# A change to a kernel

A Trainium2 kernel in raw Bass. Each change is traced through the code before it is run; then its result is given, and at the end why.

## The inputs

From the reference program:

~~~python
D_MODEL = 1024
BATCH = 1
SEQ = 256
DEPTH = 2
N_MIXERS = 3
N_HEADS = 8
HEAD_DIM = D_MODEL // N_HEADS
ROT_DIM = HEAD_DIM // 4
ROPE_THETA = 500000.0
MOBA_BLOCK = 256
MOBA_TOPK = 3
Q_CHUNK = 16
POOL_WINDOWS = (2, 4, 8, 16)
N_POOL_GROUPS = len(POOL_WINDOWS)
POOL_GROUP_DIM = D_MODEL // N_POOL_GROUPS
CONV_WIDTH = 3
D_FF = 4 * D_MODEL
NORM_EPS = 1e-6
NEG_INF = -1e30
DEPTH_2 = 1
N_MEM = 256
SSD_EXPAND = 2
D_INNER = SSD_EXPAND * D_MODEL
SSD_HEAD_DIM = 64
SSD_HEADS = D_INNER // SSD_HEAD_DIM
SSD_GROUPS = 4
SSD_STATE = 128
CONV_WIDTH_2 = 4
SSD_CHUNK = 128
XBC_DIM = D_INNER + 2 * SSD_GROUPS * SSD_STATE
MLA_HEADS = 16
QK_NOPE_DIM = 64
QK_ROPE_DIM = 32
QK_HEAD_DIM = QK_NOPE_DIM + QK_ROPE_DIM
V_HEAD_DIM = 64
Q_LORA_RANK = 384
KV_LORA_RANK = 256
ROPE_THETA_2 = 10000.0
Q_BLOCK = 128
XA_HEADS = 4
XA_HEAD_DIM = D_MODEL // XA_HEADS
N_EXPERT_GROUPS = 4
EXPERTS_PER_GROUP = 8
N_EXPERTS = N_EXPERT_GROUPS * EXPERTS_PER_GROUP
TOP_K = 2
D_EXPERT = 256
def setup_inputs(seed=0):
    out = dict(first_inputs(seed))
    for name, value in second_inputs(seed + 1).items():
        if name != "x":
            out[name + "_2"] = value
    return out
def setup_inputs(seed=0):
    import zlib
    import numpy as np
    out = dict(_drawn_inputs(seed))
    spreads = {}
    factors = {'conv_b_2': 2.972,
     'ssd_norm_2': 3.568,
     'q_a_norm_2': 5.51,
     'kv_a_norm_2': 8.0,
     'norm_xattn_2': 8.0,
     'norm_mem_2': 8.0,
     'norm_moe_2': 3.189,
     'b_router_group_2': 6.037,
     'b_router_expert_2': 7.08,
     'norm_final_2': 2.809}
    for name, (base, spread) in spreads.items():
        noise = np.random.default_rng([zlib.crc32(name.encode()), seed]).standard_normal(out[name].shape)
        drawn = base * np.exp(spread * noise) if base else spread * noise
        out[name] = jnp.asarray(drawn.astype(out[name].dtype))
    for name, factor in factors.items():
        out[name] = (out[name] * factor).astype(out[name].dtype)
    return out
~~~

## The kernel

This version passes the check below. Parts that the changes do not touch are left out, as marked.

~~~python
import math
from contextlib import ExitStack
import numpy as np
import concourse.bass as bass
from concourse import mybir
F32 = mybir.dt.float32
F32R = mybir.dt.float32r
BF16 = mybir.dt.bfloat16
I32 = mybir.dt.int32
ALU = mybir.AluOpType
ACT = mybir.ActivationFunctionType
AX_X = mybir.AxisListType.X
P = 128
TOK = 256
TB = TOK // P
D = 1024
KT = D // P
# ... lines 18 to 22 left out
FC = DFF // TOK
# ... lines 24 to 30 left out
XBC = DIN + 2 * NG * NST
MH, QK, NOPE, VH = 16, 96, 64, 64
QLR, KLR = 384, 256
XH = 4
# ... lines 35 to 47 left out
C_ID, C_ONE, C_MASK, C_CAP, C_INVF, C_IOTA, C_ROW, C_N = 0, 128, 256, 640, 768, 769, 801, 802
# ... lines 49 to 73 left out
A_MERGE, A_QH, A_KH, A_VH = 2048, 4096, 8192, 18432
# ... lines 75 to 77 left out
A_LATE = 4096
A_OUT, A_ROWS, A_POS = 12288, 14336, 14592
# ... lines 80 to 123 left out
class Counts:
# ... lines 125 to 129 left out
    def load(self, key, freed_by=None, kind=None):
# ... lines 131 to 137 left out
    def fill(self, bank, *key, units=None):
        self.bank_fills[bank] += 1
        if units is None:
            self.bank_signals[bank] += 1
        self.fills[key] = (bank, self.bank_fills[bank], units or self.bank_signals[bank], units is not None)
    def done(self, key, halves=2):
# ... lines 144 to 147 left out
    def attention(self, at):
        for i in range(at.heads + at.o_lag):
# ... lines 150 to 155 left out
            if n >= 0 and n % at.pair == 0:
                self.fill(at.o_banks[n // at.pair % len(at.o_banks)], "O", at.first + n)
    def mlp(self, i):
        self.fill(2, "norm", 2 * i + 1)
# ... lines 160 to 166 left out
        self.fill_each(stage + "y", 4, (4, 5, 6, 7), lambda j: self.done(last, 1 + j // 2))
def plan():
    c = Counts()
# ... lines 170 to 176 stand in the diff
    for j in range(8):
        c.fill(j % 2, "qk", j, units=c.done(("qkv", j)))
    c.fill_each("v1", 4, (6, 7), lambda j: c.done(("qkv", 8 + j)))
# ... lines 180 to 184 left out
    c.fill(3, "norm", 2)
# ... lines 186 to 260 left out
def build_two_blocks(nc, a, out):
    c = plan()
    W, FILL, SPLIT = c.loads, c.fills, c.split
    with ExitStack() as ctx:
# ... lines 265 to 269 left out
        consts = sb("consts_sb", [P, C_N])
# ... lines 271 to 282 left out
        std = sb("std", [P, 3, TOK])
        std_col = sb("std_col", [P, 2, TB])
        gain_both = sb("gain_both", [P, KT])
        smax = sb("smax", [P, 3, 2])
        ssum = sb("ssum", [P, 3, 2])
        srec = sb("srec", [P, 3, 2])
        rope_a = sb("rope_a", [P, 2, TOK])
        rope_b = sb("rope_b", [P, 2, TOK])
# ... lines 291 to 297 left out
        zeros = sb("zeros", [P, 512], BF16)
        eps_col = sb("eps_col", [P, 3])
# ... lines 300 to 303 left out
        with nc.sbuf_tensor("arena", [P, ARENA], F32) as arena:
# ... lines 305 to 311 left out
        psum = ctx.enter_context(nc.psum_tensor("psum", [P, 8, 512], F32))
# ... lines 313 to 315 left out
        xh = x_parts[:, 0:KT * TOK].rearrange("p (k t) -> p k t", k=KT)
        xl = x_parts[:, KT * TOK:].rearrange("p (k t) -> p k t", k=KT)
# ... lines 318 to 321 left out
        ident, ones = consts[:, C_ID:C_ID + P], consts[:, C_ONE:C_ONE + P]
# ... lines 323 to 333 left out
        pos_i = arena[:, A_POS:A_POS + TOK].bitcast(I32)
        dtt = arena[0:SH, A_DT:A_DT + 4 * TOK].rearrange("p (a t) -> p a t", a=4)
        merged = at(A_MERGE, KT, TOK)
# ... lines 337 to 341 left out
        qk = at(A_QK, 2 * H1, TOK)
# ... lines 343 to 362 left out
        sq_late = at(A_LATE, KT, TOK)
        xin = at(A_OUT, TB, D)
        mem_in = at(A_MIN, TB, D)
        gain_ones = at(A_GAINS, KT, P)
        UNIT_ORDER = units_in_order()
# ... lines 368 to 380 left out
            return i, src, *(t.rearrange("p (g n) -> p g n", g=2) for t in (high, low))
        rope_raw = sq[0:2 * ROT].rearrange("p k t -> p (k t)")[:, 0:4 * TOK].rearrange("p (b h t) -> p b h t", b=2, h=2)
        gain_pk = gain_both
# ... lines 384 to 389 stand in the diff
        sort = hid_parts[:, 1024:].rearrange("p (b j) -> p b j", b=TB)
        cols_by_place = moe_cols[:].rearrange("p (s k j) -> p s k j", s=2, k=KT)
        xe = x_parts[:].rearrange("p (b s k t) -> p b s k t", b=2, s=2, k=KT)
        acts = hid_parts[:, 0:1024].rearrange("p (b s k t) -> p b s k t", b=2, s=2, k=2)
        y_rows = sq[:].rearrange("p k t -> p (k t)").rearrange("p (b d) -> p b d", b=2)
        y_back = results[:, 0:4 * D].rearrange("p (c b d) -> p c b d", c=2, b=TB)
        y_sum = results[:, 4 * D:6 * D].rearrange("p (b d) -> p b d", b=TB)
        final_row = results[:, 6 * D:7 * D]
        before = cb_sb[:, 0:P]
        before_bits, ones_bits = (cb_sb[:, P + 64 * i:P + 64 * (i + 1)].bitcast(BF16) for i in range(2))
        mask_bits = kpe[:, 192:224].bitcast(BF16).rearrange("p (b e) -> p b e", b=TB)
        full = [sem(f"full{b}") for b in range(8)]
        made = [sem(f"made{b}") for b in range(8)]
        w_in = [sem(f"w_in{s}") for s in range(SLOTS)]
        s = {n: sem(n) for n in (
            "const_in", "const_rest", "first_rows_in", "more_rows_in", "x_in", "mem_in", "band_in", "pos_in", "par_in", "router_in", "zeros_set",
# ... lines 406 to 408 left out
            "silu_done", "act_done", "act_full", "act_high", "act_low", "y_copied", "final_sums", "final_root",
            "final_ready", "before_ready", "nat_copied",
            "sq_ready", "xn_ready", "dve_step", "att_max", "exp_done", "p_ready", "rope_done", "gains_set", "gated_folded", "queries_roped", "queries_moved0", "queries_moved1", "hid_ready",
# ... lines 412 to 418 stand in the diff
        down_in = [sem(f"down_in{i}") for i in range(2)]
        y_stored = [sem(f"y_stored{i}") for i in range(2)]
        def bank(b):
            return psum[:, b, :]
        def bank2(b):
            return psum[:, b, :].rearrange("p (m t) -> p m t", m=2)
# ... lines 425 to 427 left out
        NORM = {
            0: (x, KT, "norm_mix", 0, None, "xT"),
# ... lines 430 to 434 left out
            "raw": (x, KT, None, 0, None, "mlp1y"),
# ... lines 436 to 440 left out
        SPLIT_NORMS = [0, 1, 2, 3, "raw", 5, "merged", 8, 14]
        PLACE = {"merged": merged, 8: mem}
        PARTS = {n: (mem_high, mem_low) for n in (1, 3, "raw", 8)}
        DIRECT = (0, 1, 2, 3, "raw")
        PARTS["merged"] = tuple(moe_cols[:, (2 + i) * KT * TOK:(3 + i) * KT * TOK].rearrange("p (k t) -> p k t", k=KT)
                                for i in range(2))
        for g in range(NG):
# ... lines 448 to 454 stand in the diff
            total += KT if n == "merged" else 0 if n == 4 else NORM[n][1]
            pieces += len(PIECES.get(n, ()))
        FOLDED = [1, 3, 8, 14]
        def gain_of(n, k):
            return gain_both[:, k:k + 1] if n == "raw" else col(NORM[n][2], NORM[n][3] + k)
        def norms_before(n):
            return [m for m in SPLIT_NORMS if m != "merged" and m not in DIRECT].index(n)
# ... lines 462 to 504 left out
        def half_pieces(n, half):
            stage = SPLIT[n][0][0]
            _, src, high, low = half_views(n, half)
# ... lines 508 to 520 left out
        def _(sp):
            def rows_of(w, n):
                return w.rearrange("(k p) n -> p k n", p=P)[:, :, n]
            def wait_free(freed):
# ... lines 525 to 528 left out
                else:
                    b, _, n, _ = FILL[freed]
                    sp.wait_ge(full[b], n)
# ... lines 532 to 537 left out
            sp.dma_start(consts[:, 0:C_ONE], a["consts"][:, 0:C_ONE]).then_inc(s["const_in"], 16)
            x_rows = a["x"].rearrange("a (b p) d -> p (a b) d", p=P)
            sp.dma_start(xin, x_rows).then_inc(s["x_in"], 16)
            wq = a["attn_w_qkv"][0]
            load("qkv", 0, rows_of(wq, slice(0, TOK)), TOK)
            sp.dma_start(consts[:, C_ONE:C_N], a["consts"][:, C_ONE:C_N]).then_inc(s["const_rest"], 16)
            sp.dma_start(pos_i[0:64, :], a["positions"].to_broadcast([64, TOK])).then_inc(s["pos_in"], 16)
            sp.dma_start(pos_i[64:P, :], a["positions_2"].to_broadcast([64, TOK])).then_inc(s["pos_in"], 16)
# ... lines 546 to 557 left out
            def mlp_loads(i):
# ... lines 559 to 561 left out
                def up_down(it, n, parts=(0, 1), first=False):
                    for half in parts:
                        n0 = (2 * n - 1 + half) if n else 0
                        slot, _, freed = W[stage, n0]
# ... lines 566 to 579 left out
                slot, _, freed = W[stage, 2 * FC - 1]
# ... lines 581 to 604 left out
            b, _, n_o, _ = FILL["O", H1 + MH + XH - 1]
            sp.wait_ge(full[b], n_o)
            sp.dma_start(gain_pk[:], a["norm_moe_2"].rearrange("o (p k) -> p (o k)", p=P)).then_inc(s["gain_in"], 16)
            sp.dma_start(iota_row, a["consts"][:, C_N:]).then_inc(s["gain_in"], 16)
# ... lines 609 to 642 left out
            sp.dma_start(final_row, a["norm_final_2"].rearrange("(o d) -> o d", o=1).to_broadcast([P, D])).then_inc(
# ... lines 644 to 651 left out
        def _(pe):
            def open_bank(*key):
                b, n, _, _ = FILL[key]
                if n > 1:
                    pe.wait_ge(made[b], n - 1)
                return b
            def wait_made(*key):
                b, n, _, _ = FILL[key]
                pe.wait_ge(made[b], n)
            def weights(stage, j, k, n):
                slot, no, _ = W[stage, j]
                pe.wait_ge(w_in[slot], 16 * no)
                return ring[:, slot, 0:k * n].rearrange("p (k n) -> p k n", k=k)
            def norm_sum(n, squares=sq):
                tiles = NORM[n][1]
                b = open_bank("norm", n)
                for piece, (k0, k1) in enumerate(PIECES[n]):
                    pe.wait_ge(s["sq_ready"], SQ_NO[n] + piece + 1)
                    for k in range(k0, k1):
                        mm = pe.matmul(bank(b)[:, 0:TOK], ones, squares[:, k, :], start=(k == 0), stop=(k == tiles - 1))
                mm.then_inc(full[b], 1)
            def folded_sum(n, squares):
# ... lines 674 to 686 stand in the diff
                        mm = pe.matmul(bank2(b)[p0:p0 + width, m, :], w[:, k, c0:c0 + width], src[:, k, :],
                                       start=(k == 0), stop=(k == kt - 1))
                return mm
            BOTH = ((0, 0, P), (0, P, P))
            def project(stage, j, key, src, parts=BOTH, n=TOK):
                b = open_bank(*key)
                w = weights(stage, j, KT, n)
                product(b, w, src, KT, parts).then_inc(full[b], 1)
            def three(out, lh, ll, rh, rl, start, stop, **more):
                pe.matmul(out, lh, rh, start=start, stop=False, **more)
                pe.matmul(out, lh, rl, start=False, stop=False, **more)
                return pe.matmul(out, ll, rh, start=False, stop=stop, **more)
            def split_half(n, half, shift=0):
# ... lines 700 to 709 stand in the diff
                        if head_of is not None and m == 0:
                            wait_made("O", head_of(k))
                        mm = three(bank2(b)[0:width, m, :], high[:, k, :], low[:, k, :], parts[0][:, k, :],
                                   parts[1][:, k, :], k == 0, k == KT - 1)
                    mm.then_inc(s["units_done"], 1)
            def project_split_natural(n, b, parts=(xh, xl)):
# ... lines 716 to 724 left out
            def attention(at, scores, values, key_blocks, meanwhile=None):
                for i in range(at.heads + at.o_lag):
                    if i < at.heads:
                        b = open_bank("S", at.first + i)
                        scores(i, b).then_inc(full[b], 1)
                    n = i - at.t_lag
                    if 0 <= n < at.heads:
# ... lines 732 to 737 left out
                        mm.then_inc(full[b], 1)
# ... lines 739 to 741 left out
                    if n >= 0:
# ... lines 743 to 746 left out
                        if n % at.pair == at.pair - 1:
                            mm.then_inc(full[b], 1)
# ... lines 749 to 773 left out
            def clear_sums():
                pe.wait_ge(s["zeros_set"], 1)
                for b in range(4, 8):
                    pe.matmul(bank(b), zeros[:, 0:P], zeros[:, :], start=True, stop=False, skip_group_check=True)
            def add_down(n, buf, shift, last):
                hh = hid_h[:, buf, :].rearrange("p (k t) -> p k t", k=2)
                hl = hid_l[:, buf, :].rearrange("p (k t) -> p k t", k=2)
                for half in range(2):
                    high, low = split_half(n, half, shift)
                    for mm_ in range(4):
                        m = 4 * half + mm_
                        cc = slice(mm_ * P, (mm_ + 1) * P)
                        for k in range(2):
# ... lines 787 to 792 stand in the diff
            pe.transpose(bank(b)[:, 0:N_FIRST], rows[0:N_FIRST, 0, :],
                         consts[0:N_FIRST, C_ID:C_ID + N_FIRST]).then_inc(full[b], 1)
            pe.wait_ge(s["x_in"], 16)
            for j in range(4):
                b = open_bank("xT", j)
                for m in range(2):
                    for tb in range(TB):
# ... lines 800 to 816 stand in the diff
                pe.matmul(bank(b)[:, 0:P], qk[:, h, 0:P], qk[:, H1 + h, 0:P], start=True, stop=True)
                return pe.matmul(bank(b)[:, P:3 * P], qk[:, h, P:TOK], qk[:, H1 + h, :], start=True, stop=True)
            def values1(h, b, pt):
# ... lines 820 to 823 left out
            def wo1_part(j, ks):
                b = open_bank("wo1", j) if ks[0] == 0 else FILL["wo1", j][0]
# ... lines 826 to 848 left out
            for g in range(4):
                high, low = split_half(c.ordinal["pool", 0], g // 2)
                b = open_bank("poolz", g)
                pe.wait_ge(s["xn_ready"], XN_NO[2] + 2 * g + 2)
# ... lines 853 to 867 left out
            mm.then_inc(full[sums_bank], 1)
            pe.wait_ge(s["band_in"], 16)
            for g in range(4):
# ... lines 871 to 877 left out
                mm.then_inc(full[b], 1)
# ... lines 879 to 882 left out
            for m in range(2):
                high, low = split_half(c.ordinal["win", 0], m)
                width = high.shape[2]
                for k in range(KT):
                    if m == 0:
                        pe.wait_ge(s["xn_ready"], XN_NO["raw"] + k + 1)
# ... lines 889 to 895 left out
                if m == 0:
                    total.then_inc(full[sums_bank], 1)
# ... lines 898 to 900 left out
            pe.wait_ge(s["xn_ready"], XN_NO[5] + KT)
# ... lines 902 to 911 left out
            mm.then_inc(full[b], 1)
# ... lines 913 to 916 left out
            for g in range(NG):
                def decays(q):
# ... lines 919 to 923 left out
                    mm.then_inc(full[b], 1)
                def products():
# ... lines 926 to 933 left out
                    mm.then_inc(full[b], 1)
                    b = open_bank("bn", g)
                    pe.transpose(bank(b)[:, 0:P], xbc[:, ZT + g, 0:P], ident).then_inc(full[b], 1)
# ... lines 937 to 1195 left out
            def down(n):
# ... lines 1197 to 1200 left out
                for first, second in ((0, 0), (0, 1), (1, 0), (1, 1)):
                    half, k = (first, second) if last else (second, first)
                    i, _, high, low = unit_views(n, 4 + k)
# ... lines 1204 to 1221 left out
        def _(act):
            def wait_full(*key):
                b, _, n, by_units = FILL[key]
                act.wait_ge(s["units_done"] if by_units else full[b], n)
                return b
            def wait_made(*key):
                b, n, _, _ = FILL[key]
                act.wait_ge(made[b], n)
            fed = [0]
            def high_half(n, half, it=0, body=0):
                slot, no, _ = W[SPLIT[n][0]]
# ... lines 1233 to 1240 left out
            def feed(halves=1):
                for _ in range(min(halves, 2 * len(SPLIT) - fed[0])):
                    high_half(fed[0] // 2, fed[0] % 2)
                    fed[0] += 1
            def copy_out(dst, *key, view=None):
                b = wait_full(*key)
                act.activation(dst, view(b) if view else bank2(b), ACT.Copy).then_inc(made[b], 1)
            def norm_parts(n, k0=0, k1=KT):
                place = PLACE.get(n, sq)
                for k in range(k0, k1):
# ... lines 1251 to 1254 left out
                    act.activation(PARTS.get(n, (xh, xl))[0][:, k, :], place[:, k, :], ACT.Copy,
                                   scale=0.5 if n == "merged" else 1.0).then_inc(s["xh_ready"], 1)
# ... lines 1257 to 1261 left out
            def direct_parts(n, k0, k1):
                for k in range(k0, k1):
                    if k % 2 == 0:
                        wait_made(NORM[n][5], k // 2)
                    act.activation(PARTS.get(n, (xh, xl))[0][:, k, :], x[:, k, :], ACT.Copy,
                                   scale=gain_of(n, k)).then_inc(s["xh_ready"], 1)
            def late_square(j):
                act.activation(sq_late[:, 2 * j:2 * j + 2, :], x[:, 2 * j:2 * j + 2, :],
                               ACT.Square).then_inc(s["sq_ready"], 1)
            def late_squares():
                for j in range(KT // 2):
                    late_square(j)
            def squares(n, only=None):
                src, _, _, _, _, after = NORM[n]
                for j, (k0, k1) in enumerate(PIECES[n]):
# ... lines 1277 to 1288 left out
                    act.activation(sq[:, first + k0:first + k1, :], src[:, k0:k1, :],
                                   ACT.Square).then_inc(s["sq_ready"], 1)
            def root(n):
                b = wait_full("norm", n)
                if XN_NO[n]:
                    act.wait_ge(s["xn_ready"], XN_NO[n])
                act.activation(std[:, 0, :], bank(b)[:, 0:TOK], ACT.Sqrt, bias=eps_col[:, 0:1],
                               scale=1.0 / (NORM[n][1] * P)).then_inc(made[b], 1)
            def norm(n, halves=0, tail=0, between=None):
# ... lines 1298 to 1305 left out
            def attention(at, segments, high, meanwhile=None):
                prob, probT = PROB[at], PROB_T[at]
                for i in range(at.heads + at.o_lag):
                    if i < at.heads:
                        n = at.first + i
                        act.wait_ge(s["att_max"], 2 * (n + 1))
                        for e, (c0, c1) in enumerate(segments):
                            act.activation(prob[:, i % at.bufs, c0:c1], prob[:, i % at.bufs, c0:c1], ACT.Exp,
                                           bias=smax[:, n % 3, e:e + 1],
                                           accum_out=ssum[:, n % 3, e:e + 1]).then_inc(s["exp_done"], 1)
# ... lines 1316 to 1321 left out
                    if at.shared and i < at.heads:
                        n, (c0, c1) = at.first + i, segments[1]
                        act.wait_ge(s["srec_ready"], i + 1)
                        act.activation(prob[:, i % at.bufs, c0:c1], prob[:, i % at.bufs, c0:c1], ACT.Copy,
                                       scale=srec[:, n % 3, 1:2]).then_inc(s["p_second"], 1)
# ... lines 1327 to 1329 left out
                    if n >= 0 and n % at.pair == at.pair - 1:
                        b = wait_full("O", at.lead(n))
                        dst, src = high(n // at.pair, b)
                        act.activation(dst, src, ACT.Copy).then_inc(s["o_high"], 1)
            CAUSAL = ((0, P), (P, 3 * P))
            CROSS = ((0, TOK), (TOK, 2 * TOK))
            act.wait_ge(s["zeros_set"], 1)
            act.activation(std_col[:, 0, 0:1], eps_col[:, 0:1], ACT.Copy)
            for tile, table in ((0, ROWS_A), (1, ROWS_B)):
                r = 0
                for name, n in table:
                    v = a[name]
                    flat = {1: "a -> a", 2: "a b -> (a b)", 3: "a b c -> (a b c)"}[len(v.shape)]
                    v = v if len(v.shape) == 1 else v.rearrange(flat)
                    landed = s["first_rows_in"] if tile == 0 and r == 0 else s["more_rows_in"]
# ... lines 1345 to 1358 stand in the diff
            act.activation(std_col[:, 0, 0:1], eps_col[:, 0:1], ACT.Exp)
            def rope1_back(p):
                act.wait_ge(s["roped"], p + 1)
                for q in range(2):
                    j = 2 * p + q
# ... lines 1364 to 1370 stand in the diff
                if j >= 4 and j % 2 == 0:
                    act.wait_ge(s["rope_done"], j - 2)
# ... lines 1373 to 1380 stand in the diff
            def one_tile(t, b):
                return xh[:, t, :], bank(b)[:, 0:TOK]
            def two_tiles(t, b):
                return xh[:, 2 * t:2 * t + 2, :], bank2(b)
# ... lines 1385 to 1390 left out
            direct_parts(1, 0, 4)
# ... lines 1392 to 1395 left out
            def mlp_hidden(i):
                u, first = FILL[f"mlp{i}", "first"]
                def step(it, n, last=False):
# ... lines 1399 to 1406 left out
                    act.activation(hid_h[:, b, :], sgate[:, b, :], ACT.Copy).then_inc(s["hid_high"], 1)
# ... lines 1408 to 1414 left out
                if i:
                    act.activation(gain_ones[:, :, 0:64], consts[:, C_ONE:C_ONE + 64].rearrange(
                        "p (o t) -> p o t", o=1).to_broadcast([P, KT, 64]), ACT.Copy)
                    for k in range(KT):
                        ins = act.activation(gain_ones[:, k, 64:P], consts[:, C_ONE:C_ONE + 64], ACT.Square,
                                             scale=col("norm_final", k))
                    ins.then_inc(s["gains_set"], 1)
                    act.wait_ge(s["gains_set"], 1)
                    act.activation(gain_ones[:, :, 64:P], gain_ones[:, :, 64:P], ACT.Relu,
                                   bias=eps_col[:, 0:1]).then_inc(s["gains_set"], 1)
# ... lines 1425 to 1434 left out
            b = wait_full("norm", 2)
            act.activation(std_col[:, 0, :], bank(b)[:, 0:TB], ACT.Sqrt, bias=eps_col[:, 0:1],
                           scale=1.0 / D).then_inc(made[b], 1)
# ... lines 1438 to 1445 left out
            for j in range(KT // 2):
                direct_parts("raw", 2 * j, 2 * j + 2)
                act.activation(sq[:, 2 * j:2 * j + 2, :], x[:, 2 * j:2 * j + 2, :], ACT.Square).then_inc(s["sq_ready"], 1)
            feed(2)
            b = wait_full("norm", 4)
# ... lines 1451 to 1459 left out
            for table in (sin_t, cos_t):
                act.activation(table[0:64, :], table[64:P, :], ACT.Copy).then_inc(s["tables_moved"], 1)
# ... lines 1462 to 1465 left out
            act.activation(dtt[:, 0, :], dtt[:, 1, :], ACT.Exp, scale=-1.0).then_inc(s["dt_e"], 1)
# ... lines 1467 to 1470 left out
            def conv_first(j):
# ... lines 1472 to 1474 left out
                for t in (2 * j, 2 * j + 1):
                    ins = act.activation(convb[:, t % 4, :], bank2(b)[:, t % 2, :], ACT.Identity,
                                         bias=col("conv_b_2", t), scale=col("conv_w_2", 3 * (XBC // P) + t))
                ins.then_inc(s["conv_first"], 1)
            for j in range(12):
# ... lines 1480 to 1487 left out
                if j == 5:
                    act.wait_ge(s["xn_ready"], XN_NO[6])
                    for n in (6, 7):
                        b = wait_full("norm", n)
                        act.activation(std[:, n - 5, :], bank(b)[:, 0:TOK], ACT.Sqrt, bias=eps_col[:, 0:1],
                                       scale=1.0 / (NORM[n][1] * P)).then_inc(made[b], 1)
                if j == 8:
                    act.wait_ge(s["dt_u"], 3)
                    act.activation(dtt[:, 2, 0:P], dta[:, 1, 0:P], ACT.Exp, bias=dta[:, 1, P - 1:P],
                                   scale=-1.0).then_inc(s["dt_e"], 1)
# ... lines 1498 to 1741 left out
            for tb in range(TB):
                for half in range(2):
                    part = slice(half * 512, (half + 1) * 512)
                    act.wait_ge(s["y_scaled"], 8 + 3 * tb + 2 + half)
                    act.activation(y_back[:, 0, tb, part], y_sum[:, tb, part], ACT.Square,
                                   accum_out=sums[:, 2 * half + tb:2 * half + tb + 1]).then_inc(s["final_sums"], 1)
                act.wait_ge(s["half_mean"], 2 + tb)
                act.wait_ge(s["final_sums"], 2 * tb + 2)
                act.activation(roots[:, 2 + tb:3 + tb], sums[:, 2 + tb:3 + tb], ACT.Sqrt, bias=half_mean[:, tb:tb + 1],
                               scale=1.0 / D).then_inc(s["final_root"], 1)
        @block.vector
        def _(dve):
            steps = [0]
            def link(ins):
                steps[0] += 1
                ins.then_inc(s["dve_step"], 1)
                dve.wait_ge(s["dve_step"], steps[0])
            def wait_full(*key):
                b, _, n, by_units = FILL[key]
                dve.wait_ge(s["units_done"] if by_units else full[b], n)
                return b
            def wait_made(*key):
                b, n, _, _ = FILL[key]
                dve.wait_ge(made[b], n)
# ... lines 1766 to 1771 left out
            def feed(halves=1):
                for _ in range(min(halves, 2 * len(SPLIT) - fed[0])):
                    low_half(fed[0] // 2, fed[0] % 2)
                    fed[0] += 1
# ... lines 1776 to 1789 left out
            def low_parts(n, k0=0, k1=KT):
                for k in range(k0, k1):
                    low_part(n, k)
            def scaled_norm(n):
                src, tiles, gain, first, _, _ = NORM[n]
                wait_made("norm", n)
                link(dve.reciprocal(std[:, 1, :], std[:, 0, :]))
                for k in range(tiles):
                    dve.scalar_tensor_tensor(PLACE.get(n, sq)[:, k, :], src[:, k, :], col(gain, first + k),
                                             std[:, 1, :], ALU.mult, ALU.mult).then_inc(s["xt_ready"], 1)
# ... lines 1800 to 1806 left out
            def norm(n, halves=0, tail=0):
                src, tiles, gain, first, dst, _ = NORM[n]
                feed(halves)
                wait_made("norm", n)
                link(dve.reciprocal(std[:, 1, :], std[:, 0, :]))
                if n not in SPLIT_NORMS:
                    for k in range(tiles):
                        dve.scalar_tensor_tensor(dst[:, k, :], src[:, k, :], col(gain, first + k), std[:, 1, :],
                                                 ALU.mult, ALU.mult).then_inc(s["xn_ready"], 1)
# ... lines 1816 to 1828 left out
            def rope1(p):
# ... lines 1830 to 1834 left out
                dve.tensor_tensor(t, rope_a[r], rope_b[r], ALU.add).then_inc(s["roped"], 1)
            def rope_key():
# ... lines 1837 to 1839 left out
                dve.tensor_tensor(kpe[r, :], rope_a[r, 0, :], rope_b[r, 0, :], ALU.add).then_inc(s["kpe_roped"], 1)
# ... lines 1841 to 1852 left out
            def attention(at, segments, scale, masked, low, meanwhile=None, early=None):
# ... lines 1854 to 1856 left out
                for i in range(at.heads + at.low_lag):
# ... lines 1858 to 1875 left out
                    if 0 <= j < at.heads:
                        n, buf = at.first + j, j % at.bufs
                        dve.wait_ge(s["exp_done"], 2 * (n + 1))
                        if at.shared:
                            dve.reciprocal(srec[:, n % 3, :], ssum[:, n % 3, :]).then_inc(s["srec_ready"], 1)
# ... lines 1881 to 1889 left out
                    if n >= 0 and n % at.pair == at.pair - 1:
# ... lines 1891 to 1894 left out
                        dve.tensor_tensor(dst, src, high.bitcast(F32), ALU.subtract).then_inc(made[b], 1)
            def one_tile(t, b):
                return xl[:, t, :], bank(b)[:, 0:TOK], xh[:, t, :]
            def two_tiles(t, b):
                return xl[:, 2 * t:2 * t + 2, :], bank2(b), xh[:, 2 * t:2 * t + 2, :]
            CAUSAL = ((0, P), (P, 3 * P))
            CROSS = ((0, TOK), (TOK, 2 * TOK))
            dve.memset(eps_col[:, 0:1], EPS)
            dve.memset(eps_col[:, 1:2], EPS * EPS)
            link(dve.memset(eps_col[:, 2:3], 4 * EPS))
            dve.memset(zeros[:], 0.0).then_inc(s["zeros_set"], 1)
            b = wait_full("cols", 0)
            dve.tensor_copy(cols[:, 0:N_FIRST], bank(b)[:, 0:N_FIRST]).then_inc(made[b], 1)
            wait_made("cols", 0)
# ... lines 1909 to 1960 stand in the diff
                      lambda i: feed((2, 2, 2, 0, 1, 1)[i] if i < 6 else 0))
            add_to_x("wo1", 0)
# ... lines 1963 to 1966 left out
            low_parts(1, 0, 4)
# ... lines 1968 to 1970 left out
            low_parts(1, 4, 6)
# ... lines 1972 to 1976 left out
            def mlp_square(i):
                u, first = FILL[f"mlp{i}", "first"]
                def step(it, n, last=False):
# ... lines 1980 to 1988 left out
                    dve.tensor_tensor(hid_l[:, b, :], sgate[:, b, :], hid_h[:, b, :].bitcast(F32),
                                      ALU.subtract).then_inc(s["hid_ready"], 1)
# ... lines 1991 to 1997 left out
                wait_made("norm", 2 * i + 1)
# ... lines 1999 to 2010 left out
                def add_scaled(j):
                    dve.wait_ge(s["y_scaled"], 4 * i + j + 1)
                    pair = x[:, 2 * j:2 * j + 2, :]
                    dve.tensor_tensor(pair, pair, scaled[j % 2], ALU.add).then_inc(made[FILL[f"mlp{i}y", j][0]], 1)
# ... lines 2015 to 2023 left out
            wait_made("norm", 2)
            dve.reciprocal(std_col[:, 1, :], std_col[:, 0, :]).then_inc(s["col_ready"], 1)
# ... lines 2026 to 2509 left out
            def wait_full(*key):
                b, _, n, _ = FILL[key]
                pool.wait_ge(full[b], n)
            def wait_made(*key):
                b, n, _, _ = FILL[key]
                pool.wait_ge(made[b], n)
# ... lines 2516 to 2592 left out
~~~

## The check

Each version is built for the chip and then run in the instruction-level simulator with its race detector on. The run must end, and the outputs must be finite and agree with the reference within bounds. A version can fail by a data race, a semaphore race, a deadlock, NaN or inf, wrong values, a read of memory that it has not written, or a refusal by the build. The simulator fills memory that was never written with NaN and refuses most reads of bytes that still belong to an earlier tile. The race detector takes semaphore waits and drains, with what follows from them, as order. Queue order serves between TensorE's matmuls and transposes, except in the row-tile case below; on another engine it does not order a compute instruction's write after an earlier compute instruction's read, whatever the distance. It also counts as data races, when nothing orders them, two engines on one PSUM bank and 32-partition quadrant, reads included; two matmuls from different row tiles of one tiling mode into one bank and quadrant; and two Pool instructions in which different Q7 cores both read or both write the same 16 partitions, the cores being counted from each operand's start partition. A wait on an engine's compute instruction covers its earlier compute instructions. Most reads of SBUF or PSUM bytes last written under another tensor's name are refused, padding included.

## Change 1, to the kernel above

~~~diff
--- before.py
+++ after.py
@@ -170,7 +170,6 @@
     c.fill(0, "cols", 0)
     c.fill_each("xT", 4, (1, 2, 3, 4))
     c.fill(4, "norm", 0)
-    c.fill(5, "column", 0)
     c.fill(6, "cols", 1)
     for j in range(12):
         c.load(("qkv", j), kind="cols" if j < 8 else "k")
@@ -384,6 +383,7 @@
         iota_row = std[:].rearrange("p b t -> p (b t)")[:, 0:2 * TOK]
         act_nat = iota_row.rearrange("p (b f) -> p b f", b=2)
         silu_out = [sin_t, cos_t]
+        root_diag = rope_a[:, 0, :].rearrange("p (b t) -> p b t", b=TB)
         squares_out = results[:, 0:2 * D].rearrange("p (i t) -> p i t", i=2 * TB)
         x_nat = x[:].rearrange("p k t -> p (k t)").rearrange("p (b d) -> p b d", b=TB)
         nat_parts = x_parts[:].rearrange("p (s b d) -> p s b d", s=2, b=TB)
@@ -412,7 +412,7 @@
             "gate_silu", "z_high", "z_low", "srec_ready", "p_second", "dt_ready", "conv_done", "xw_ready", "cs_ready", "ea_ready", "dec_ready",
             "m_ready", "y_ready", "z_tanh", "ssd_roots", "kpe_copied", "kpe_roped", "rope_raw", "roped", "tables_moved", "hi_ready",
             "lo_ready", "units_done", "hid_high", "o_high", "both_ready", "latent_high", "latent_low",
-            "folded", "fold_step", "acum_high", "acum_low", "row_ready",
+            "folded", "fold_step", "acum_high", "acum_low", "row_ready", "x_summed", "root_first",
             "conv_first", "col_ready", "y_scaled", "xt_ready", "xh_ready", "out_stored", "rt_sub",
             "rt_exp", "dt_u", "dt_e", "angle", "sines")}
         pair_in = [sem(f"pair_in{i}") for i in range(3)]
@@ -448,7 +448,7 @@
             NORM[10 + g] = (zs[:, 4 * g:4 * g + 4, :], 4, "ssd_norm_2", 4 * g, zs[:, 4 * g:4 * g + 4, :], None)
         NORM_ORDER = [0, 1, 2, 3, "raw", 5, 4, 6, 7, 10, 11, 12, 13, "merged", 8, 14]
         PIECES = {n: [(0, NORM[n][1])] if n in (6, 7) else [(k, k + 2) for k in range(0, NORM[n][1], 2)]
-                  for n in NORM_ORDER if n not in ("merged", "raw", 5)}
+                  for n in NORM_ORDER if n not in (0, "merged", "raw", 5)}
         SQ_NO, XN_NO, total, pieces = {}, {}, 0, 0
         for n in NORM_ORDER:
             XN_NO[n], SQ_NO[n] = total, pieces
@@ -674,13 +674,6 @@
                 b = open_bank("norm", n)
                 pe.wait_ge(s["folded"], FOLDED.index(n) + 1)
                 pe.matmul(bank(b)[:, 0:TOK], ones, squares[:, 0, :], start=True, stop=True).then_inc(full[b], 1)
-            def column_of_row(*key):
-                pe.wait_ge(s["row_ready"], key[1] + 1)
-                b = open_bank(*key)
-                for tb in range(TB):
-                    mm = pe.matmul(bank(b)[:, tb:tb + 1], std[0:1, 1, tb * P:(tb + 1) * P], ones[0:1, 0:1],
-                                   start=True, stop=True)
-                mm.then_inc(full[b], 1)
             def product(b, w, src, kt, parts):
                 for m, (p0, c0, width) in enumerate(parts):
                     for k in range(kt):
@@ -700,10 +693,12 @@
                 _, _, high, low = half_views(n, half)
                 pe.wait_ge(s["lo_ready"], shift + (2 * n + half + 1))
                 return high, low
-            def project_split(n, b, xn_from=None, shift=0, parts=(xh, xl), head_of=None):
+            def project_split(n, b, xn_from=None, shift=0, parts=(xh, xl), head_of=None, between=None):
                 for m in range(2):
                     high, low = split_half(n, m, shift)
                     width = high.shape[2]
+                    if m and between is not None:
+                        between()
                     for k in range(KT):
                         if xn_from is not None and m == 0:
                             pe.wait_ge(s["xn_ready"], xn_from + k + 1)
@@ -787,6 +782,9 @@
                             mm = three(bank2(4 + m // 2)[:, m % 2, :], high[:, k, cc], low[:, k, cc], hh[:, k, :],
                                        hl[:, k, :], False, last and k == 1, skip_group_check=True)
                     mm.then_inc(s["units_done"], 1)
+            pe.wait_ge(s["zeros_set"], 1)
+            for _ in range(14):
+                pe.matmul(bank(7), zeros[:, 0:P], zeros[:, :], start=True, stop=True)
             pe.wait_ge(s["const_in"], 16)
             pe.wait_ge(s["first_rows_in"], 16)
             b = open_bank("cols", 0)
@@ -800,17 +798,20 @@
                         mm = pe.transpose(bank2(b)[:, m, tb * P:(tb + 1) * P],
                                           xin[:, tb, (2 * j + m) * P:(2 * j + m + 1) * P], ident)
                 mm.then_inc(full[b], 1)
+            def root_row():
+                pe.wait_ge(s["const_rest"], 16)
+                pe.wait_ge(s["row_ready"], 1)
+                b = open_bank("norm", 0)
+                for tb in range(TB):
+                    mm = pe.matmul(bank(b)[:, tb * P:(tb + 1) * P], ones, root_diag[:, tb, :], start=True, stop=True)
+                mm.then_inc(full[b], 1)
             for j in range(8):
-                project_split(j, open_bank("qk", j), XN_NO[0] if j == 0 else None)
-                if j == 0:
-                    pe.wait_ge(s["const_rest"], 16)
-                    norm_sum(0, sq_late)
+                project_split(j, open_bank("qk", j), XN_NO[0] if j == 0 else None, between=root_row if j == 1 else None)
+                if j == 1:
                     pe.wait_ge(s["more_rows_in"], 16 * (len(ROWS_A) - 1 + len(ROWS_B)))
                     b = open_bank("cols", 1)
                     pe.transpose(bank(b)[:, 0:N_A], rows[0:N_A, 0, :], consts[0:N_A, C_ID:C_ID + N_A])
                     pe.transpose(bank(b)[:, P:P + N_B], rows[0:N_B, 1, :], consts[0:N_B, C_ID:C_ID + N_B]).then_inc(full[b], 1)
-                if j == 4:
-                    column_of_row("column", 0)
             project_split_natural(8, open_bank("v1", 0))
             def scores1(h, b):
                 pe.wait_ge(s["rope_done"], 5 + h // 2)
@@ -1345,14 +1346,23 @@
                     act.dma_start(rows[r:r + n, tile, :], v.rearrange("(r c) -> r c", c=P)).then_inc(landed, 16)
                     r += n
             wait_made("cols", 0)
-            direct_parts(0, 0, 2)
+            def input_high(k0, k1):
+                for k in range(k0, k1):
+                    b = wait_full("xT", k // 2)
+                    act.activation(xh[:, k, :], bank2(b)[:, k % 2, :], ACT.Copy,
+                                   scale=gain_of(0, k)).then_inc(s["xh_ready"], 1)
+            input_high(0, 4)
             feed(1)
-            direct_parts(0, 2, 6)
-            feed(1)
-            direct_parts(0, 6, KT)
-            late_squares()
+            input_high(4, KT)
+            feed(3)
+            act.wait_ge(s["x_in"], 16)
+            for tb in range(TB):
+                act.activation(sq_late[:, 4 * tb:4 * tb + 4, :], xin[:, tb, :].rearrange("p (k t) -> p k t", k=4),
+                               ACT.Square, accum_out=ssum[:, 0, tb:tb + 1]).then_inc(s["x_summed"], 1)
+            act.wait_ge(s["x_summed"], TB)
+            act.activation(std_col[:, 0, :], ssum[:, 0, :], ACT.Sqrt, bias=eps_col[:, 0:1],
+                           scale=1.0 / D).then_inc(s["root_first"], 1)
             feed(4)
-            root(0)
             act.wait_ge(s["angle"], 1)
             act.activation(sin_t[:], rope_b[:, 0, :], ACT.Sin).then_inc(s["sines"], 1)
             act.activation(cos_t[:], rope_b[:, 1, :], ACT.Sin).then_inc(s["sines"], 1)
@@ -1364,7 +1374,7 @@
                     act.activation(qk[0:ROT, 2 * j:2 * j + 2, :], rope_raw[q * ROT:(q + 1) * ROT, p % 2],
                                    ACT.Copy).then_inc(s["rope_done"], 1)
             for j in range(8):
-                feed(2 if j < 7 else 0)
+                feed(2 if j < 6 else 0)
                 if j % 2 and j > 1:
                     rope1_back((j - 3) // 2)
                 wait_made("qk", j)
@@ -1373,8 +1383,7 @@
                 q = j % 2
                 act.activation(rope_raw[q * ROT:(q + 1) * ROT, j // 2 % 2], qk[0:ROT, 2 * j:2 * j + 2, :],
                                ACT.Copy).then_inc(s["rope_raw"], 1)
-            copy_out(std_col[:, 1, :], "column", 0, view=lambda b: bank(b)[:, 0:TB])
-            wait_made("column", 0)
+            act.wait_ge(s["row_ready"], 1)
             column_scaled(v1[:, :, 0:TOK], "v1", 0)
             feed(2)
             rope1_back(3)
@@ -1909,52 +1918,66 @@
             def input_out(j):
                 b = wait_full("xT", j)
                 dve.tensor_copy(x[:, 2 * j:2 * j + 2, :], bank2(b)).then_inc(made[b], 1)
+            def input_low(k0, k1):
+                for k in range(k0, k1):
+                    dve.wait_ge(s["xh_ready"], k + 1)
+                    x_turned = bank2(FILL["xT", k // 2][0])[:, k % 2, :]
+                    dve.scalar_tensor_tensor(xl[:, k, :], x_turned, gain_of(0, k), xh[:, k, :].bitcast(F32),
+                                             ALU.mult, ALU.subtract).then_inc(s["xn_ready"], 1)
+            input_low(0, 4)
+            feed(1)
+            input_low(4, KT)
+            feed(1)
             input_out(0)
             input_out(1)
-            wait_made("xT", 0)
-            low_parts(0, 0, 2)
+            feed(1)
             input_out(2)
+            input_out(3)
             feed(1)
-            input_out(3)
-            wait_made("xT", 3)
-            low_parts(0, 2, 6)
+            dve.wait_ge(s["root_first"], 1)
+            link(dve.reciprocal(std_col[:, 1, :], std_col[:, 0, :]))
+            for tb in range(TB):
+                ins = dve.tensor_scalar(root_diag[:, tb, :], ident, std_col[:, 1, tb:tb + 1], None, ALU.mult)
+            ins.then_inc(s["row_ready"], 1)
             feed(1)
-            low_parts(0, 6)
-            feed(4)
-            dve.wait_ge(s["pos_in"], 32)
-            dve.wait_ge(s["const_rest"], 16)
-            ang, turns, red, comp = rope_a[:, 0, :], rope_a[:, 1, :], rope_b[:, 0, :], rope_b[:, 1, :]
-            magic = 1.5 * 2.0 ** 23
-            c1 = 6.28125
-            c2 = float(np.float32(round((2 * math.pi - c1) * 2 ** 20) / 2 ** 20))
-            c3 = 2 * math.pi - c1 - c2
-            link(dve.tensor_copy(ang, pos_i[:]))
-            link(dve.tensor_scalar(ang, ang, consts[:, C_INVF:C_INVF + 1], None, ALU.mult))
-            link(dve.tensor_scalar(turns, ang, 1 / (2 * math.pi), magic, ALU.mult, ALU.add))
-            link(dve.tensor_scalar(turns, turns, magic, None, ALU.subtract))
-            link(dve.scalar_tensor_tensor(red, turns, -c1, ang, ALU.mult, ALU.add))
-            link(dve.scalar_tensor_tensor(red, turns, -c2, red, ALU.mult, ALU.add))
-            link(dve.scalar_tensor_tensor(red, turns, -c3, red, ALU.mult, ALU.add))
-            link(dve.tensor_scalar(red, red, 3.1415925, -3.1415925, ALU.min, ALU.max))
-            link(dve.scalar_tensor_tensor(comp, red, -1.0, red, ALU.mult, ALU.max))
-            dve.tensor_scalar(comp, comp, -1.0, math.pi / 2, ALU.mult, ALU.add).then_inc(s["angle"], 1)
+            b = wait_full("norm", 0)
+            dve.tensor_copy(std[:, 1, :], bank(b)[:, 0:TOK]).then_inc(made[b], 1)
             wait_made("norm", 0)
-            dve.reciprocal(std[:, 1, :], std[:, 0, :]).then_inc(s["row_ready"], 1)
-            dve.wait_ge(s["row_ready"], 1)
-            dve.wait_ge(s["sines"], 2)
+            def angles():
+                dve.wait_ge(s["pos_in"], 32)
+                dve.wait_ge(s["const_rest"], 16)
+                ang, turns, red, comp = rope_a[:, 0, :], rope_a[:, 1, :], rope_b[:, 0, :], rope_b[:, 1, :]
+                magic = 1.5 * 2.0 ** 23
+                c1 = 6.28125
+                c2 = float(np.float32(round((2 * math.pi - c1) * 2 ** 20) / 2 ** 20))
+                c3 = 2 * math.pi - c1 - c2
+                link(dve.tensor_copy(ang, pos_i[:]))
+                link(dve.tensor_scalar(ang, ang, consts[:, C_INVF:C_INVF + 1], None, ALU.mult))
+                link(dve.tensor_scalar(turns, ang, 1 / (2 * math.pi), magic, ALU.mult, ALU.add))
+                link(dve.tensor_scalar(turns, turns, magic, None, ALU.subtract))
+                link(dve.scalar_tensor_tensor(red, turns, -c1, ang, ALU.mult, ALU.add))
+                link(dve.scalar_tensor_tensor(red, turns, -c2, red, ALU.mult, ALU.add))
+                link(dve.scalar_tensor_tensor(red, turns, -c3, red, ALU.mult, ALU.add))
+                link(dve.tensor_scalar(red, red, 3.1415925, -3.1415925, ALU.min, ALU.max))
+                link(dve.scalar_tensor_tensor(comp, red, -1.0, red, ALU.mult, ALU.max))
+                dve.tensor_scalar(comp, comp, -1.0, math.pi / 2, ALU.mult, ALU.add).then_inc(s["angle"], 1)
             for j in range(9):
                 if j < 8:
                     b = wait_full("qk", j)
                     dve.tensor_tensor(qk[:, 2 * j:2 * j + 2, :], bank2(b), pair_bcast(std[:, 1, :]),
                                       ALU.mult).then_inc(made[b], 1)
                 if j < 7:
-                    feed(2)
+                    feed(2 if j else 3)
+                if j == 0:
+                    angles()
                 if j == 1:
                     b = wait_full("cols", 1)
                     dve.tensor_copy(cols[:, N_FIRST:N_A], bank(b)[:, N_FIRST:N_A])
                     link(dve.tensor_copy(cols[:, P:P + N_B], bank(b)[:, P:P + N_B]))
                     i, k = COL["norm_final"], COL["norm_mix_2"]
                     dve.tensor_tensor(gain_both[:], cols[:, i:i + KT], cols[:, k:k + KT], ALU.mult).then_inc(made[b], 1)
+                if j == 2:
+                    dve.wait_ge(s["sines"], 2)
                 if j and j % 2 == 0:
                     rope1(j // 2 - 1)
             attention(MOBA, CAUSAL, float(P) ** -0.5, True, one_tile,
~~~

### Trace

1. The diff, hunk by hunk.
 - plan: drops the fill of "column" on bank 5, so bank 5's later counts fall by one.
 - views: `root_diag` over `rope_a[:, 0, :]`, shape [128, 2, 128].
 - semaphores: adds `x_summed` and `root_first`.
 - PIECES: norm 0 leaves, so SQ_NO falls by four for later norms.
 - PE helpers: `column_of_row` goes; `project_split` gains `between`.
 - PE start: 14 zero matmuls on bank 7.
 - PE loop: `root_row` in the middle of qk 1; cols 1 moves after qk 1.
 - ACT: `input_high` reads the xT banks (PSUM) instead of `x`; squares come from `xin` with accumulators into `ssum`; `root_first`; feed counts move; `copy_out` of the column becomes a wait on `row_ready`.
 - DVE: `input_low` reads the xT banks; `input_out` comes later; `root_diag`; copy of norm 0 into `std`; `angles()` moves into the loop.

2. Bank and fill counts. xT j=0..3 takes banks 1, 2, 3, 4. Norm 0 is the second fill of bank 4, so `open_bank("norm", 0)` waits `made[4] >= 1`, which `input_out(3)` gives. The norm copy on DVE, `.then_inc(made[b], 1)`, gives `made[4]` = 2, where the removed `root(0)` used to give it. The column's open, its `full` increment and the ACT `copy_out` that incremented `made[5]` all leave together, so bank 5 stays balanced.

3. The zero matmuls. `pe.wait_ge(s["zeros_set"], 1)` precedes them, and DVE sets zeros before its first wait on PE, so there is no cycle. The operands are BF16 [128,128] and [128,512], and the output is one 2 KiB bank of fp32. Bank 7 gets no `full` increment. Its first planned fill in the printed plan is v1, written by the same PE queue, where queue order serves. This closes.

4. The sq_ready counts. The old four increments came from `late_squares()`, removed at this place. The wait `SQ_NO[n] + piece + 1` for later norms falls by four as PIECES drops 0. `pieces += len(PIECES.get(n, ()))` accepts the missing key, and `norm_sum(0, sq_late)` is gone too. The counts agree.

5. The root. `xin[:, tb, :]` holds one token per partition, 1024 values, seen as [128,4,256], the same shape as `sq_late[:, 4 * tb:4 * tb + 4, :]`. Each accumulator goes to `ssum[:, 0, tb:tb+1]`, so the sum is per token, and scale 1/D with EPS is the right mean. ACT waits `x_summed >= 2` before the Sqrt, which also covers its earlier Copy into `std_col[:, 0, 0:1]`. DVE waits `root_first`, then links the reciprocal. Does the later `act.activation(std_col[:, 0, 0:1], ..., ACT.Exp)` overwrite a value still being read? ACT first waits `angle >= 1`, which DVE gives after the linked reciprocal. Closed.

6. The row. `root_diag[:, tb, :]` is the identity times the column. The matmul with `ones` sums the diagonal over partitions, so column t of the output is the root of token t on all 128 partitions. The identity is known to be in place for DVE, because it waited through ACT's `xh_ready` on xT transposes that PE made after `const_in`. `ones` is covered by `const_rest` in `root_row`. `angles()` later overwrites `rope_a[:, 0, :]`; DVE has by then waited `full[4]` for norm 0, so the PE read is done. Two `start=True` matmuls in one bank write disjoint columns and accumulate nothing, so clearing bits does no harm.

7. Is there a wait cycle around `root_row`? PE, before it, needs `lo_ready` 1 to 4 and `made[1] >= 1`. DVE feeds halves 0, 1, 2, 3 and runs `input_out` 0 to 3 before waiting on `root_first`. ACT feeds 1 + 3 = 4 halves before giving `root_first`. PE has finished units 0 to 2 without needing the row. DVE's half 4 comes before its wait for norm 0. How many split buffers there are is in omitted lines; from two buffers up, half 4 needs at most unit 2 (the third) done, which PE has done. No cycle shows. ACT feeds 8 and then 12, 20 in all as before (6 + 14).

8. The new PSUM reads. `input_high` runs k = 0..3, then 4..7:
 `b = wait_full("xT", k // 2)`
 `act.activation(xh[:, k, :], bank2(b)[:, k % 2, :], ...).then_inc(s["xh_ready"], 1)`
 `input_low` does `dve.wait_ge(s["xh_ready"], k + 1)` and reads `bank2(FILL["xT", k // 2][0])[:, k % 2, :]`.
 By hand, k=0: ACT waits `full[1]`, reads bank 1 columns 0 to 255 and raises `xh_ready` to 1. DVE passes its wait for 1 and reads bank 1 columns 0 to 255. k=1 on ACT: its wait is `full[1]` again, already met, so it reads bank 1 columns 256 to 511 at once. Does anything make ACT's k=1 read and DVE's k=0 read ordered?

9. Test of that question. DVE's k=0 read needs only ACT's k=0. ACT's k=1 read waits on nothing from DVE: the loop holds no wait but `wait_full`, and `xn_ready` is waited on by PE, not by ACT, here. So ACT on bank 1, columns 256 to 511, and DVE on bank 1, columns 0 to 255, run on all 128 partitions with no order between them. The Trainium skill's PSUM page says that ScalarE and VectorE reading one bank and quadrant at once collide, reads against reads and disjoint columns included, so the different columns do not help. The check counts exactly this as a data race. The old code had ACT and DVE read `x` in SBUF after `made`, so the banks had DVE as their only reader.

10. The same for the later trips. k=2, 3 on bank 2: ACT raises `xh_ready` to 3 after k=2, DVE may start k=2 while ACT reads k=3. k=4, 5 is bank 3 and k=6, 7 is bank 4, alike. A wait for the pair's second part, or a wait of ACT on DVE, is absent. Timing makes it likely too: ACT issues k=1 straight after k=0, while DVE starts on k=0's signal. If DVE lags, it is still unordered, though by luck not simultaneous on some trips.

11. Remaining places. `input_out(j)` reads the xT banks after `input_low(4, KT)`, whose waits reach `xh_ready` 8, so ACT's reads are all finished: ordered. `input_low`'s operand set is one PSUM tensor, an SBUF pointer scalar and one SBUF tensor, so the limit of one PSUM tensor input holds. ACT's wait on `row_ready` covers `std_col[:, 1, :]`, which is written before it on DVE and linked.

12. Weighing. Arithmetic, counts, banks and wait graph hold on the printed lines. The one fault is the unordered pair of ACT and DVE reads on banks 1 to 4, met at k=0 and k=1 at the very start, ahead of any output. The forecast is a data race of the PSUM bank kind.

Verdict before the run: it fails with a data race (chance of passing: 4 in 100).

### Result

The version failed with a data race.

~~~text
PsumBankConflict: PSUM bank conflict (core 0): DVE READ(psum) and the earlier Activation READ(psum) both use PSUM bank 1, partitions 0-31, and nothing orders them: the earlier instruction is Activation instruction #17 and engine DVE is only synchronized with Activation instructions through #16.
Prior Instruction I-9827 : ACT Activation wait:S[full1]>=1 out=[dt.float32r@xnorm_parts_set+256:[[4096, 128], [1, 256]]] in=[dt.float32@psum_set+768:[[4096, 128], [1, 256]], 0, dt.float32@cols_set+1:[[256, 128], [1, 1]], 0] func=ActivationFunctionType.Copy  update:S[xh_ready]++1
Current Instruction I-12821 : DVE TensorScalarPtr wait:S[xh_ready]>=1 out=[dt.float32r@xnorm_parts_set+2048:[[4096, 128], [1, 256]]] in=[dt.float32@psum_set+512:[[4096, 128], [1, 256]], dt.float32@cols_set:[[256, 128], [1, 1]], dt.float32@xnorm_parts_set:[[4096, 128], [1, 256]]] op0=AluOpType.mult reverse0=False op1=AluOpType.subtract reverse1=False apply_transpose=False is_tensor_scalar_addr=False is_scalar_tensor_tensor=True is_tensor_tensor_scan=False negate_second_output=False  update:S[xn_ready]++1
~~~

## Trying a fix

Steps 8 and 9 found this: `S[xh_ready]>=1` on DVE covers Activation through #16, while Activation #17 (k=1) still reads bank 1. `input_low` has to wait for both ACT reads of the bank; ACT never returns to it. One wait mends banks 1 to 4.

~~~diff
--- before.py
+++ after.py
@@ -1921,5 +1921,5 @@
             def input_low(k0, k1):
                 for k in range(k0, k1):
-                    dve.wait_ge(s["xh_ready"], k + 1)
+                    dve.wait_ge(s["xh_ready"], k - k % 2 + 2)
                     x_turned = bank2(FILL["xT", k // 2][0])[:, k % 2, :]
                     dve.scalar_tensor_tensor(xl[:, k, :], x_turned, gain_of(0, k), xh[:, k, :].bitcast(F32),
~~~

The waits become 2, 2, 4, 4, 6, 6, 8, 8, so both ACT reads of a bank end before DVE's first. ACT waits on nothing from DVE between the two parts of a pair, so no cycle arises, and no count changes. `input_out` still follows `xh_ready` 8, which orders PE's refills. The remaining risk is a second fault hidden by this early stop, in the moved angles, the feeds or an omitted user of a changed buffer. Chance of passing: 85 in 100.

The patched version passed the check.

The run confirms that the wait cures the fault in the simulator, with the rest of change 1 in place; the patched version was not run on a chip. It gives up only DVE's work on a pair's first tile beside ACT's read of the second, an overlap the rule forbids. "ACT never returns to it" holds within `input_high` only: ACT's `wait_full("norm", 2)` later reads bank 3, which `c.fill(3, "norm", 2)` refills.

## Why change 1 failed

The rule is in the Trainium skill's PSUM page: two engines on one bank and quadrant at once collide, reads against reads and disjoint columns included. Before the change only DVE read the xT fills of these banks, and ACT took `x` from SBUF after `made`. On a chip an overlap raises `PSUM_COLLISION` and readers mostly get wrong data, so the result would be at risk whenever the two overlap in time; this kernel on a chip is not run.

The trace in hindsight. The forecast was right. Steps 8 and 9 decided it, and their argument for the race holds. Step 9's "the banks had DVE as their only reader" is true of the xT fills only: the removed `root(0)` had ACT read norm 0 in bank 4. Step 6 says "the root of token t" where `std_col[:, 1, :]` holds the reciprocal of that root. Step 7 rested partly on left-out lines ("How many split buffers there are is in omitted lines"). The patched version, which differs from the failing one only in the wait, passed, so the doubts about the row, the bank counts and the wait cycle in steps 2 to 7 are settled for the simulator.

To carry over. When a change makes two engines read a PSUM bank that one engine read before, check that every access of the one engine is ordered before or after every access of the other to the same bank and quadrant, whatever columns they touch.
